# A change to a kernel

A Trainium2 kernel in raw Bass. Each change is traced through the code before it is run; then its result is given, and at the end why.

## The inputs

From the reference program:

~~~python
D_MODEL = 1024
BATCH = 1
SEQ = 128
DEPTH = 2
DEC_BATCH = 1
DEC_SEQ = 128
PAST_LEN = 128
GRID_W = 64
HEAD_DIM = 64
W_GROUP = D_MODEL // 4
H_GDN = W_GROUP // HEAD_DIM
H_RET = W_GROUP // HEAD_DIM
H_NAT = W_GROUP // HEAD_DIM
SC_WIDTH = W_GROUP
GDN_CONV = 3
SC_CONV = 3
CHUNK = 64
WIN_ROWS = 8
WIN_COLS = 16
QBLOCK = 128
ROPE_BASE = 10000.0
N_GROUPS = 4
EXPERTS_PER_GROUP = 8
N_EXPERTS = N_GROUPS * EXPERTS_PER_GROUP
TOP_K = 2
EXPERT_FF = 256
EPS = 1e-6
IN_SIZES = (3 * W_GROUP, W_GROUP, 2 * H_GDN, 2 * H_GDN, 3 * W_GROUP, W_GROUP, 3 * W_GROUP, 3 * SC_WIDTH)
IN_WIDTH = 3 * W_GROUP + W_GROUP + 4 * H_GDN + 4 * W_GROUP + 3 * W_GROUP + 3 * SC_WIDTH
kernel_name = 'hybrid_diffusion_parallel_heads_step'
~~~

The reference program's inputs, by name, type and shape:

~~~text
x_prompt: float32 [1, 128, 1024]
x_sample: float32 [1, 128, 1024]
state_gdn: float32 [1, 2, 2, 4, 64, 64]
state_ret: float32 [1, 2, 2, 4, 64, 64]
cache_nat_k: float32 [1, 2, 128, 4, 64]
cache_nat_v: float32 [1, 2, 128, 4, 64]
c: float32 [1, 1024]
c_ctx: float32 [1024]
ada_w: float32 [2, 1024, 6144]
ada_b: float32 [2, 6144]
norm_mix_w: float32 [2, 1024]
norm_ffn_w: float32 [2, 1024]
w_in: float32 [2, 1024, 3600]
gdn_conv_w: float32 [2, 3, 768]
gdn_a_log: float32 [2, 2, 4]
gdn_dt_bias: float32 [2, 2, 4]
gdn_norm_w: float32 [2, 64]
ret_gamma_logit: float32 [2, 2, 4]
nat_q_norm_w: float32 [2, 64]
nat_k_norm_w: float32 [2, 64]
nat_rpb: float32 [2, 4, 15, 31]
sc_conv_w: float32 [2, 3, 256]
w_out: float32 [2, 1024, 1024]
router_group_w: float32 [2, 1024, 4]
router_group_b: float32 [2, 4]
router_expert_w: float32 [2, 1024, 32]
router_expert_b: float32 [2, 32]
moe_w_gate: float32 [2, 32, 1024, 256]
moe_w_up: float32 [2, 32, 1024, 256]
moe_w_down: float32 [2, 32, 256, 1024]
~~~

## The kernel

This version passes the check below. Parts that the changes do not touch are left out, as marked.

~~~python
import math
from contextlib import ExitStack
import numpy as np
import concourse.bass as bass
from concourse import mybir
F32 = mybir.dt.float32
I32 = mybir.dt.int32
F32R = mybir.dt.float32r
ACT = mybir.ActivationFunctionType
ALU = mybir.AluOpType
AX = mybir.AxisListType
P = 128
D_MODEL, DEPTH = 1024, 2
KT = D_MODEL // P
NS = 2
TOK = NS * P
HEADS, HD = 4, 64
GRID_W, WIN_ROWS, WIN_COLS = 64, 8, 16
N_GROUPS, PER_GROUP, FF = 4, 8, 256
N_EXPERTS = N_GROUPS * PER_GROUP
QUAD, CAP = 4, 32
QUADS = N_EXPERTS // QUAD
PIECES = 4
PIECE_DMAS = (2, 2, 1, 1)
ROUTER = N_GROUPS + N_EXPERTS
EPS = 1e-6
BIG = 1e30
QK_SCALE = HD ** -0.5
LEVELS = 7
RING, SLOT = 4, 6144
ADA_SLOTS, IN_SLOTS, OUT_SLOTS = 8, 5, 3
HEAD_SLOTS = ADA_SLOTS + IN_SLOTS + OUT_SLOTS
ADA_TILES = 6
ADA_FIRST = 3
ADA_UNITS = ADA_TILES * KT
def ada_piece(s, level):
    own = ADA_FIRST + (2 if s == 0 else 4)
    if level < 0:
        return own, 0, 2 * ADA_UNITS // 3
    if level == 0:
        return own, 2 * ADA_UNITS // 3, ADA_UNITS // 3
    if s == 0:
        return ADA_FIRST + 3, (level - 1) * (ADA_UNITS // 6), ADA_UNITS // 6
    return None, 0, 0
def inverse_count(s, level, g, transposed, lowest):
    per_group = 4 * (LEVELS - 1 - lowest) + 2
    if level == LEVELS - 1:
        return s * per_group + per_group - 1 + g
    return s * per_group + 4 * (level - lowest) + 2 * g + 1 + transposed
def head_landed(l, n):
    j = n % RING
    return l * (16 * HEAD_SLOTS // RING + 16 * PIECE_DMAS[j] * QUADS) + 16 * (n // RING + 1)
def piece_landed(l, q, i):
    return l * (16 * HEAD_SLOTS // RING + 16 * PIECE_DMAS[i] * QUADS) + 16 * HEAD_SLOTS // RING + 16 * PIECE_DMAS[i] * (q + 1)
def ada_load(i):
    return i if i < ADA_FIRST else i + IN_SLOTS
def in_load(i):
    return ADA_FIRST + i
def out_load(i):
    return ADA_SLOTS + IN_SLOTS + i
TOKCOLS = 16 + 2 * HEADS * HD
OUT_TILES = (4, 2, 2)
assert HEAD_SLOTS % RING == 0 and PIECES == RING and QUAD * CAP == P and QUAD * SLOT == RING * SLOT
def layout(*parts):
    at, out = 0, {}
    for name, width in parts:
        out[name] = slice(at, at + width)
        at += width
    return out, at
CONST, CONST_W = layout(
    ("ident", P), ("zeros", P), ("ones", P), ("blockones", P), ("upto_f", P), ("upto_b", P),
    ("after_f", P), ("after_b", P), ("rot", P), ("cos", P), ("sin", P), ("lag_f", P), ("lag_b", P),
    ("cross_f", P), ("cross_b", P), ("colmask", GRID_W), ("fold", 2 * ADA_TILES), ("idx", 2), ("prio", PER_GROUP),
    ("levels", 2 * LEVELS * P))
PARAM, PARAM_W = layout(
# ... lines 76 to 79 left out
ARENA, ARENA_W = layout(
# ... lines 81 to 83 left out
GROUP_W = 8 * 512
PER = dict(
# ... lines 86 to 88 left out
    qk_sq=1, qk_mm=1, qk_rs=1, qk_dve=1, pad_act=1, pad_pool=1, gpad_act=1, gpad_pool=1, rope_mm=1, rope_dve=1, rpad_act=1, rpad_pool=1,
    p_hi=12, p_lo=12, zeroed=2, param_dma=16, layer_done=1,
    nat_mm=1, nat_max=1, nat_exp=1, nat_p=1, nat_tr=1, nat_pt=1, nat_o=1, nat_out=1,
    ret_exp=1, ret_mm=1, ret_a=1, ret_kt=1, ret_kd=1, ret_o=1, ret_sf=1, ret_st=1, ret_og=1,
    ret_mean=1, ret_sq=1, ret_var=1, ret_rs=1, ret_out=1,
    vnp_zero=1, gr_mm=8, gr_mask=4, gr_exp=4, gr_dec=4, gcol_mm=2, gcol_exp=2, vt_mm=2, vt_act=2,
    ks_mm=2, z_dve=2, inv_c=28, inv_dmm=28, inv_dev=24, inv_umm=44, inv_upd=52,
    vn_mm=4, vn_dve=4, qd_g=1, qd_mm=1, qd_exp=1, qd_dve=1, kd_dve=1, gs_mm=1, gs_st=1, go_mm=2, go_dve=2,
    gn_sq=1, gn_mm=1, gn_rs=1, gn_out=1,
    out_mm=3, res_dve=3, route_mm=1, route_exp1=1, route_d1=1, route_exp2=1, route_d2=1, route_dve=1,
    h_hi=1, h_lo=1, route_oh=1, ht_mm=4, ht_act=4, rank_mm=1, flag=1, sel=4, selw=4,
    ga_mm=16, ga_act=8, ga_dve=8, st_mm=8, st_act=8, silu=8, act_dve=8, tr_mm=8, act_t=8,
    d_mm=8, y_act=8, y_dve=8, sc_mm=8, piece_mm=32, y_mm=4,
)
def build_trunk(nc, src, dst):
    with ExitStack() as ctx:
        def sb(name, *shape):
            return ctx.enter_context(nc.sbuf_tensor(name, list(shape), F32))
        def two_types(name, *shape):
            with nc.sbuf_tensor(name, list(shape), F32) as plain:
                pass
            rounded = ctx.enter_context(nc.sbuf_tensor(name + "_r", list(shape), F32R))
            return plain, rounded
        with nc.sbuf_tensor("ring_all", [P, RING * SLOT], F32) as ring_all:
            pass
        ring, ring_r = zip(*(two_types(f"ring{j}", P, SLOT) for j in range(RING)))
        xT = sb("xT", P, KT, TOK)
        hT, hT_r = two_types("hT", P, KT, TOK)
# ... lines 117 to 143 left out
        most = ctx.enter_context(nc.sbuf_tensor("most", [P, 1], I32))
        ps = ctx.enter_context(nc.psum_tensor("ps", [P, 8, 512], F32))
        sem = {name: ctx.enter_context(nc.semaphore(name)) for name in PER}
        slot_in = [ctx.enter_context(nc.semaphore(f"slot_in{j}")) for j in range(RING)]
        const_in = ctx.enter_context(nc.semaphore("const_in"))
        cond_in = ctx.enter_context(nc.semaphore("cond_in"))
        cond_zero = ctx.enter_context(nc.semaphore("cond_zero"))
        cond_e = ctx.enter_context(nc.semaphore("cond_silu"))
        state_out = ctx.enter_context(nc.semaphore("state_out"))
        kv_out = ctx.enter_context(nc.semaphore("kv_out"))
        y_out = ctx.enter_context(nc.semaphore("y_out"))
        gen = {name: ctx.enter_context(nc.semaphore("gen_" + name))
               for name in ("go", "in", "gu", "silu", "act", "tr", "t")}
        chain_dve = ctx.enter_context(nc.semaphore("chain_dve"))
        chain_act = ctx.enter_context(nc.semaphore("chain_act"))
        def C(name):
            return const[:, CONST[name]]
        def Q(name):
            return param[:, PARAM[name]]
        def A(name):
            return arena[:, ARENA[name]]
        def bc(ap, *shape):
            return ap.broadcast_to([P, *shape])
# ... lines 167 to 183 left out
        def group(g, part):
            at = g0 + g * GROUP_W + part * 512
            return arena[:, at:at + 512].rearrange("p (h c) -> p h c", h=HEADS)
# ... lines 187 to 189 left out
        qdec = arena[:, tail + 1024:tail + 1536].rearrange("p (g j c) -> p g j c", g=2, j=2)
        assert tail + 1536 <= ARENA_W
        MOE, MOE_W = layout(
            ("norm2", 2048), ("ht", 2 * D_MODEL), ("sel", 2 * N_EXPERTS * CAP), ("selw", 2 * N_EXPERTS * CAP), ("xg", 2 * D_MODEL),
            ("sel_t", 2 * TOK), ("g_silu", FF), ("gat", FF), ("act_t", FF), ("ysb", D_MODEL),
            ("mask", 2 * N_EXPERTS), ("rank", 2 * N_EXPERTS), ("gen_t", 2 * TOK))
        assert MOE_W <= ARENA_W
        def M(name):
            return arena[:, MOE[name]]
        h_lo = hT_r[:]
        ph_hi, pw_hi = (arena_r[:, ARENA["gpad"]].rearrange("p (k t) -> p k t", k=KT),
                        [arena_r[:, at:at + 2048].rearrange("p (k n) -> p k n", k=KT) for at in (ARENA["norm"].start, ARENA["npad"].start)])
        ht = M("ht").rearrange("p (s n) -> p s n", s=2)
        sel, selw = (M(name).rearrange("p (s e c) -> p s e c", s=2, e=N_EXPERTS) for name in ("sel", "selw"))
        sel_cols, selw_cols = (M(name).rearrange("p (s n) -> p s n", s=2) for name in ("sel", "selw"))
        xg = M("xg").rearrange("p (b k c) -> p b k c", b=2, k=KT)
        sel_t = M("sel_t").rearrange("p (b t) -> p b t", b=2)
        g_silu, gat, act_t, ysb = M("g_silu"), M("gat"), M("act_t"), M("ysb")
        mask, rank = (M(name).rearrange("p (s e) -> p s e", s=2) for name in ("mask", "rank"))
        gen_t = M("gen_t").rearrange("p (k t) -> p k t", k=2)
        piece_at = (0, 8192, 16384, 20480)
        def up_gate(i, e, k):
            slot = ring_all[:, piece_at[i]:piece_at[i] + 8192].rearrange("p (e w k n) -> p e w k n", e=QUAD, w=2, k=4)
            return slot[:, e, :, k, :]
        def down_rows(kk, e, half):
            slot = ring_all[:, piece_at[2 + kk]:piece_at[2 + kk] + 4096].rearrange("p (e h n) -> p e h n", e=QUAD, h=2)
            return slot[:, e, half, :]
        norm2 = arena[:, 0:2048]
        nat_s = norm[:, 0:1536]
        nat_t = A("raw")[:, 0:1536]
        ef = arena[:, ARENA["sb"].start:ARENA["sb"].start + 512].rearrange("p (h c) -> p h c", h=HEADS)
        eb = arena[:, ARENA["sb"].start + 512:ARENA["sb"].start + 1024].rearrange("p (h c) -> p h c", h=HEADS)
        qx = arena[:, ARENA["ub"].start:ARENA["ub"].start + 512].rearrange("p (d j c) -> p d j c", d=2, j=2)
        ret_a = norm[:, 0:1024].rearrange("p (s h c) -> p s h c", s=2, h=HEADS)
        ret_kd = norm[:, 1024:1536].rearrange("p (d n) -> p d n", d=2)
        upto = [C("upto_f"), C("upto_b")]
        after = [C("after_f"), C("after_b")]
        s_gdn = Q("s_gdn").rearrange("p (d j c) -> p d j c", d=2, j=2)
        s_ret = Q("s_ret").rearrange("p (d j c) -> p d j c", d=2, j=2)
        ck = Q("ck").rearrange("p (h c) -> p h c", h=HEADS)
        cv = Q("cv").rearrange("p (h c) -> p h c", h=HEADS)
        def bank(b, width=512):
            return ps[:, b, 0:width]
        def heads(ap):
            return ap.rearrange("p (h c) -> p h c", h=HEADS)
        def unit_slot(v):
            return 1 + v // 3, slice(v % 3 * 2 * P, (v % 3 + 1) * 2 * P)
        def tiles768(ap, cols):
            return ap.rearrange("p (k n) -> p k n", k=KT)[:, :, cols]
        def proj_bank(u):
            return (u + 2) % 8
        block = ctx.enter_context(nc.Block())
        def rise(layer, name, n):
            return layer * PER[name] + n
        class Links:
            def __init__(self):
                self.count = 0
            def next(self):
                self.count += 1
                return self.count
            def restart(self):
                self.count = 0
        @block.sync
        def _(sp):
            sp.dma_start(condT, src["condT"]).then_inc(cond_in, 16)
            def ring_in(n, what):
                rows, width = what
                sp.dma_start(ring[n % RING][:, 0:width], rows).then_inc(slot_in[n % RING], 16)
            loads = [None] * HEAD_SLOTS
            for i in range(ADA_SLOTS):
                loads[ada_load(i)] = ("ada_w", i, SLOT, "ada_mm", i + 1)
            for i in range(IN_SLOTS):
                loads[in_load(i)] = ("w_feat", i - 1, SLOT, "proj_mm", 3 * i + 3)
            loads[in_load(0)] = ("w_tok", None, KT * TOKCOLS, "proj_mm", 3)
            for i in range(OUT_SLOTS):
                loads[out_load(i)] = ("w_out", sum(OUT_TILES[:i]) * KT * P, OUT_TILES[i] * KT * P, "out_mm", i + 1)
            def head_slot(l, i):
                name, part, width, _, _ = loads[i]
                if name == "w_tok":
                    return src[name][l], width
                if name == "w_out":
                    return src[name][l][:, part:part + width], width
                return src[name][l, part], width
            def slot_free(l, i):
                if i < HEAD_SLOTS:
                    _, _, _, name, n = loads[i]
                    sp.wait_ge(sem[name], rise(l, name, n))
                else:
                    sp.wait_ge(sem["piece_mm"], rise(l, "piece_mm", i - HEAD_SLOTS + 1))
            def piece_in(i, four):
                to = ring_all[:, piece_at[i]:piece_at[i] + (8192 if i < 2 else 4096)]
                if i < 2:
                    for w in range(2):
                        rows = four[:, :, w * 2048 + i * 1024:w * 2048 + (i + 1) * 1024].rearrange("e p r -> p e r")
                        sp.dma_start(to.rearrange("p (e w r) -> p e w r", e=QUAD, w=2)[:, :, w, :], rows).then_inc(slot_in[i], 16)
                else:
                    rows = four[:, :, 4096 + (i - 2) * D_MODEL:4096 + (i - 1) * D_MODEL].rearrange("e p r -> p e r")
                    sp.dma_start(to.rearrange("p (e r) -> p e r", e=QUAD), rows).then_inc(slot_in[i], 16)
            for l in range(DEPTH):
                for i in range(HEAD_SLOTS):
                    if i >= RING:
                        slot_free(l, i - RING)
                    elif l > 0:
                        last = max(p for p in range(PIECES) if piece_at[p] < (i + 1) * SLOT)
                        slot_free(l - 1, HEAD_SLOTS + N_EXPERTS - PIECES + last)
                    ring_in(i, head_slot(l, i))
                    if l == 0 and i == 0:
                        sp.dma_start(xT[:], src["xT"]).then_inc(const_in, 16)
                        sp.dma_start(const[:], src["const"]).then_inc(const_in, 16)
                    if i == RING - 1:
                        if l > 0:
                            sp.wait_ge(sem["layer_done"], l + 1)
                        sp.dma_start(param[:], src["param"][l]).then_inc(sem["param_dma"], 16)
                for i in range(PIECES):
                    for j in range(piece_at[i] // SLOT, (piece_at[i] + (8192 if i < 2 else 4096) - 1) // SLOT + 1):
                        slot_free(l, HEAD_SLOTS - RING + j)
                    piece_in(i, src["moe"][l, 0:QUAD])
                with sp.Fori(1, QUADS) as turn:
                    e4 = turn * QUAD
                    for i in range(PIECES):
                        sp.wait_ge(sem["piece_mm"], e4 + (l * PER["piece_mm"] + i - PIECES + 1))
                        piece_in(i, src["moe"][l, bass.ds(e4, QUAD)])
            sp.wait_ge(sem["layer_done"], DEPTH + 1)
            sp.dma_start(dst["yT"], xT[:]).then_inc(y_out, 16)
            sp.wait_ge(y_out, 16)
        @block.tensor
        def _(pe):
            mm = nc.tensor.matmul
            def in_slot(l, i):
                pe.wait_ge(slot_in[i % RING], head_landed(l, i))
            with pe.Fori(0, DEPTH) as l:
                pe.wait_ge(cond_e, 1)
                pe.wait_ge(sem["layer_done"], rise(l, "layer_done", 1))
                def ada(i, bank_in, units=range(ADA_UNITS)):
                    if units[0] == 0:
                        in_slot(l, ada_load(i))
                    slot = ring[ada_load(i) % RING][:]
                    for u in units:
                        m, k = divmod(u, KT)
                        lead = 2 * (ADA_TILES - 1 - m)
                        j = 32 * (k % 4)
                        last = mm(ps[j:j + 32, bank_in, 0:P], condp[:, k, lead:lead + 32], slot[:, k * 768 + m * P:k * 768 + (m + 1) * P],
                                  start=u < 4, stop=u >= ADA_UNITS - 4, tile_position=(0, j), skip_group_check=True)
                    if units[-1] == ADA_UNITS - 1:
                        last.then_inc(sem["ada_mm"], 1)
                def ada_transpose(i, bank_out):
                    pe.wait_ge(const_in, 32)
                    pe.wait_ge(sem["ada_row"], rise(l, "ada_row", i + 1))
                    mm(ps[:, bank_out, 0:2 * ADA_TILES], adarow[:], C("fold"),
                       start=True, stop=True).then_inc(sem["ada_tr"], 1)
                def norm_sum(squares, part, bank_in, tiles):
                    pe.wait_ge(sem["norm_sq"], rise(l, "norm_sq", part))
                    for k in tiles:
                        last = mm(bank(bank_in, TOK), C("ones"), squares[:, k * TOK:(k + 1) * TOK], start=k == 0, stop=k == KT - 1)
                    if tiles[-1] == KT - 1:
                        last.then_inc(sem["norm_mm"], 1)
# ... lines 346 to 465 left out
                def half_blocks(out, h, left, right):
                    for c in range(2):
                        part = slice(HD * c, HD * (c + 1))
                        last = mm(ps[part, out, h * P + HD * c:h * P + HD * (c + 1)], left[:, h, part], right[:, h, part],
                                  start=True, stop=True, tile_position=(0, HD * c), skip_group_check=True)
                    return last
# ... lines 472 to 631 left out
                mm(ps[:, 1, 64:96], C("ones"), mask[:, 1], start=False, stop=True).then_inc(sem["rank_mm"], 1)
                def piece_here(q, i):
                    pe.wait_ge(slot_in[i], piece_landed(l, q, i))
                def gather(q):
                    pe.wait_ge(sem["sel"], rise(l, "sel", q // 2 + 1))
                    for half in range(2):
                        for k in range(4):
                            for s in range(NS):
                                at = (4 * half + k) * P
                                last = mm(ps[:, 5 + half, k * P:(k + 1) * P], ht[:, s, at:at + P], sel_cols[:, s, q * P:(q + 1) * P],
                                          start=s == 0, stop=s == 1)
                        last.then_inc(sem["ga_mm"], 1)
                def weights_turned(q):
                    pe.wait_ge(sem["selw"], rise(l, "selw", q // 2 + 1))
                    if q > 0:
                        pe.wait_ge(sem["st_act"], rise(l, "st_act", q))
                    for s in range(NS):
                        last = nc.tensor.transpose(ps[:, 7, TOK + s * P:TOK + (s + 1) * P], selw_cols[:, s, q * P:(q + 1) * P], ident)
                    last.then_inc(sem["st_mm"], 1)
                def gate_up(q):
                    pe.wait_ge(sem["ga_act"], rise(l, "ga_act", q + 1))
                    pe.wait_ge(sem["ga_dve"], rise(l, "ga_dve", q + 1))
                    for i in range(2):
                        piece_here(q, i)
                        for k in range(4):
                            for e in range(QUAD):
                                rows = slice(CAP * e, CAP * (e + 1))
                                last = mm(ps[rows, 4, :].rearrange("p (w n) -> p w n", w=2), xg[:, q % 2, 4 * i + k, rows], up_gate(i, e, k),
                                          start=i + k == 0, stop=i == 1 and k == 3, tile_position=(0, CAP * e), skip_group_check=True)
                        last.then_inc(sem["piece_mm"], 1)
                def down(q):
                    for kk in range(2):
                        piece_here(q, 2 + kk)
                        for half in range(2):
                            for e in range(QUAD):
                                rows = slice(CAP * e, CAP * (e + 1))
                                last = mm(ps[rows, 5 + half, :], act_t[:, kk * P + CAP * e:kk * P + CAP * (e + 1)], down_rows(kk, e, half),
                                          start=kk == 0, stop=kk == 1, tile_position=(0, CAP * e), skip_group_check=True)
                            if kk == 1 and half == 0:
                                last.then_inc(sem["d_mm"], 1)
                        last.then_inc(sem["piece_mm"], 1)
                def scatter(q):
                    for f in range(KT):
                        if f == 0:
                            pe.wait_ge(sem["y_act"], rise(l, "y_act", q + 1))
                            pe.wait_ge(sem["st_act"], rise(l, "st_act", q + 1))
                        if f == 4:
                            pe.wait_ge(sem["y_dve"], rise(l, "y_dve", q + 1))
                        last = mm(ps[:, f // 2, (f % 2) * TOK:(f % 2 + 1) * TOK], ysb[:, f * P:(f + 1) * P], sel_t[:, q % 2, :],
                                  start=q == 0 and f % 2 == 0, stop=q == QUADS - 1, skip_group_check=True)
                        if q == QUADS - 1 and f % 2:
                            last.then_inc(sem["y_mm"], 1)
                    if q < QUADS - 1:
                        last.then_inc(sem["sc_mm"], 1)
                pe.wait_ge(const_in, 32)
                pe.wait_ge(sem["flag"], rise(l, "flag", 1))
                fullest = pe.value_load(most[0:1, 0:1], min_val=0, max_val=TOK)
                with pe.If(fullest < CAP + 1):
                    pe.wait_ge(sem["ht_act"], rise(l, "ht_act", 4))
                    gather(0)
                    weights_turned(0)
                    for q in range(QUADS):
                        gate_up(q)
                        if q < QUADS - 1:
                            gather(q + 1)
                            weights_turned(q + 1)
                        pe.wait_ge(sem["act_dve"], rise(l, "act_dve", q + 1))
                        pe.wait_ge(sem["st_act"], rise(l, "st_act", min(q + 2, QUADS)))
                        for kk in range(2):
                            last = nc.tensor.transpose(ps[:, 7, kk * P:(kk + 1) * P], gat[:, kk * P:(kk + 1) * P], ident)
                        last.then_inc(sem["tr_mm"], 1)
                        pe.wait_ge(sem["act_t"], rise(l, "act_t", q + 1))
                        if q < QUADS - 1:
                            pe.wait_ge(sem["ga_act"], rise(l, "ga_act", q + 2))
                            pe.wait_ge(sem["ga_dve"], rise(l, "ga_dve", q + 2))
                        down(q)
                        scatter(q)
                    pe.sem_inc(sem["sc_mm"], 1)
                with pe.Else():
                    pe.wait_ge(sem["ht_act"], rise(l, "ht_act", 4))
                    pe.wait_ge(sem["selw"], rise(l, "selw", 4))
                    for q in range(QUADS - 1):
                        for i in range(PIECES):
                            piece_here(q, i)
                            pe.sem_inc(sem["piece_mm"], 1)
                    for i in range(PIECES):
                        piece_here(QUADS - 1, i)
                    pe.sem_inc(gen["go"], 1)
                    for b in range(4):
                        mm(bank(b), C("zeros"), const[:, 0:512], start=True, stop=True, skip_group_check=True)
                    w_gu = ring[0][:, 0:4096].rearrange("p (w k n) -> p k w n", w=2, k=KT)
                    w_d = ring[0][:, 4096:6144].rearrange("p (k n) -> p k n", k=2)
                    with pe.Fori(0, N_EXPERTS) as e:
                        pe.wait_ge(gen["in"], 16)
                        pe.sem_clear(gen["in"])
                        for s in range(NS):
                            for k in range(KT):
                                last = mm(bank(4 + s).rearrange("p (w n) -> p w n", w=2), hT[:, k, s * P:(s + 1) * P], w_gu[:, k],
# ... lines 730 to 732 left out
                        for s in range(NS):
                            for kk in range(2):
                                last = nc.tensor.transpose(ps[:, 7, kk * TOK + s * P:kk * TOK + (s + 1) * P],
                                                           xg[:, s, kk, :], ident)
                        last.then_inc(gen["tr"], 1)
                        pe.wait_ge(gen["t"], e + 1)
                        for f in range(KT):
                            for kk in range(2):
                                last = mm(ps[:, f // 2, (f % 2) * TOK:(f % 2 + 1) * TOK], w_d[:, kk, f * P:(f + 1) * P], gen_t[:, kk, :],
                                          start=False, stop=True, skip_group_check=True)
                        last.then_inc(gen["go"], 1)
                    pe.wait_ge(gen["go"], N_EXPERTS + 1)
                    for name in gen:
                        pe.sem_clear(gen[name])
                    pe.sem_inc(sem["piece_mm"], PIECES)
# ... lines 748 to 750 left out
        def _(act):
# ... lines 752 to 756 left out
            with act.Fori(0, DEPTH) as l:
# ... lines 758 to 760 left out
                def square_sums():
                    at = 0
                    for i, tiles in enumerate(OUT_TILES):
                        act.wait_ge(sem["res_dve"], rise(l, "res_dve", i + 1))
                        go(norm2[:, at * TOK:(at + tiles) * TOK], xT[:, at:at + tiles, :].rearrange("p k t -> p (k t)"),
                           ACT.Square).then_inc(sem["norm_sq"], 1)
                        at += tiles
                def inverse_rms(n):
                    act.wait_ge(sem["norm_mm"], rise(l, "norm_mm", n))
                    go(rstd[:], bank(1 if n == 1 else 5, TOK), ACT.Ln, bias=EPS, scale=1.0 / D_MODEL).then_inc(chain_act, 1)
                    act.wait_ge(chain_act, links.next())
                    go(rstd[:], rstd[:], ACT.Exp, scale=-0.5).then_inc(sem["norm_rs"], 1)
                def modulate(n):
                    act.wait_ge(sem["h_scaled"], rise(l, "h_scaled", n + 1))
                    which, sh = (0, 0) if n == 1 else (1, 24)
                    for k in range(4):
                        for s in range(NS):
                            t = hT[:, k, s * P:(s + 1) * P]
                            last = go(t, t, ACT.Identity, bias=adaT[:, sh + k, s:s + 1], scale=scale1[:, which, k, s:s + 1])
                    last.then_inc(sem["h_act"], 1)
                def ada_rows(i, bank_in):
                    act.wait_ge(sem["ada_mm"], rise(l, "ada_mm", i + 1))
                    if i > 0:
                        act.wait_ge(sem["ada_tr"], rise(l, "ada_tr", i))
                    go(adarow[:], ps[:, bank_in, 0:P], ACT.Copy).then_inc(sem["ada_row"], 1)
# ... lines 786 to 793 left out
                def unit_high(v):
                    i, cols = unit_slot(v)
                    if v % 3 == 0:
                        n = in_load(i)
                        act.wait_ge(slot_in[n % RING], head_landed(l, n))
                    if v > 1:
                        act.wait_ge(sem["proj_mm"], rise(l, "proj_mm", v + 2))
                    go(pw_hi[v % 2], tiles768(ring[in_load(i) % RING][:], cols), ACT.Copy).then_inc(sem["p_hi"], 1)
                def copy_unit(u, out, how=ACT.Copy):
                    act.wait_ge(sem["proj_mm"], rise(l, "proj_mm", u + 1))
                    go(out, bank(proj_bank(u)), how).then_inc(sem["proj_act"], 1)
# ... lines 805 to 923 left out
                links.restart()
                def gathered(q):
                    act.wait_ge(sem["ga_mm"], rise(l, "ga_mm", 2 * q + 1))
                    go(xg[:, q % 2, 0:4, :].rearrange("p k c -> p (k c)"), bank(5), ACT.Copy).then_inc(sem["ga_act"], 1)
                    act.wait_ge(sem["st_mm"], rise(l, "st_mm", q + 1))
                    go(sel_t[:, q % 2, :], ps[:, 7, TOK:2 * TOK], ACT.Copy).then_inc(sem["st_act"], 1)
                act.wait_ge(const_in, 32)
                act.wait_ge(sem["flag"], rise(l, "flag", 1))
                fullest = act.value_load(most[0:1, 0:1], min_val=0, max_val=TOK)
                with act.If(fullest < CAP + 1):
                    gathered(0)
                    for q in range(QUADS):
                        act.wait_ge(sem["piece_mm"], rise(l, "piece_mm", PIECES * q + 2))
                        go(g_silu, bank(4, FF), ACT.Silu).then_inc(sem["silu"], 1)
                        if q < QUADS - 1:
                            gathered(q + 1)
                        act.wait_ge(sem["d_mm"], rise(l, "d_mm", q + 1))
                        if q > 0:
                            act.wait_ge(sem["sc_mm"], rise(l, "sc_mm", q))
                        go(ysb[:, 0:512], bank(5), ACT.Copy).then_inc(sem["y_act"], 1)
                with act.Else():
                    with act.Fori(0, N_EXPERTS) as e:
                        act.wait_ge(gen["go"], e + 1)
                        act.dma_start(ring[0][:], src["moe"].rearrange("l e p n -> (l e) p n")[bass.ds(l * N_EXPERTS + e, 1)].rearrange("o p n -> (o p) n"))\
                           .then_inc(gen["in"], 16)
                        for s in range(NS):
                            act.wait_ge(gen["gu"], e * 2 + (s + 1))
                            go(xg[:, s, 2:4, :].rearrange("p k c -> p (k c)"), bank(4 + s, FF), ACT.Silu).then_inc(gen["silu"], 1)
                    for name in ("ga_act", "st_act", "silu", "y_act"):
                        act.sem_inc(sem[name], PER[name])
        @block.vector
        def _(dve):
            V = nc.vector
            tt, ts, stt, copy = V.tensor_tensor, V.tensor_scalar, V.scalar_tensor_tensor, V.tensor_copy
            V.memset(natm[:], 0.0).then_inc(sem["layer_done"], 1)
            dve.wait_ge(const_in, 32)
            with dve.Fori(0, DEPTH) as l:
                links = Links()
                dve.wait_ge(sem["layer_done"], rise(l, "layer_done", 1))
# ... lines 963 to 966 left out
                def ada_columns(i, bank_out):
                    dve.wait_ge(sem["ada_tr"], rise(l, "ada_tr", i + 1))
                    m = slice(ADA_TILES * i, ADA_TILES * (i + 1))
                    tt(adaT[:, m, :], ps[:, bank_out, 0:2 * ADA_TILES].rearrange("p (m s) -> p m s", s=NS),
                       bc(Q("ada_b")[:, m].unsqueeze(2), ADA_TILES, NS), ALU.add).then_inc(sem["ada_dve"], 1)
                def norm_scale(n, at, name):
                    return stt(scale1[:, n], adaT[:, at:at + KT, :], 1.0, bc(Q(name).unsqueeze(2), KT, NS), ALU.add, ALU.mult)
# ... lines 974 to 1006 left out
                dve.wait_ge(chain_dve, links.next())
                stt(spa, spx, -1.0, spx, ALU.mult, ALU.max).then_inc(sem["sp_in"], 1)
                dve.wait_ge(sem["h_hi"], rise(l, "h_hi", 1))
                tt(h_lo, hT[:], ph_hi, ALU.subtract).then_inc(sem["h_lo"], 1)
                def unit_low(v):
                    dve.wait_ge(sem["p_hi"], rise(l, "p_hi", v + 1))
                    i, cols = unit_slot(v)
                    tt(tiles768(ring_r[in_load(i) % RING][:], cols), tiles768(ring[in_load(i) % RING][:], cols), pw_hi[v % 2],
                       ALU.subtract).then_inc(sem["p_lo"], 1)
                def conv_tap(tap, out, inp, taps, tiles):
                    for m in range(tiles):
                        k = taps[:, 3 * m + tap:3 * m + tap + 1]
                        t = inp[:, m, :, tap:tap + P]
                        o = out(m)
                        last = ts(o, t, k, None, ALU.mult) if tap == 0 else stt(o, t, k, o, ALU.mult, ALU.add)
                    return last
# ... lines 1023 to 1034 left out
                dve.wait_ge(sem["sp_act"], rise(l, "sp_act", 1))
                stt(spx, spx, 0.0, spe, ALU.max, ALU.add).then_inc(chain_dve, 1)
                dve.wait_ge(chain_dve, links.next())
                stt(gdec[:], spx[:, 0:16].rearrange("p (s n) -> p s n", s=2), -1.0, bc(nega[:].unsqueeze(1), 2, 8), ALU.mult, ALU.mult)
# ... lines 1039 to 1085 left out
                dve.wait_ge(chain_dve, links.next())
                V.tensor_reduce(natm[:], nat_s.rearrange("p (n k) -> p n k", k=P), AX.X, ALU.max).then_inc(chain_dve, 1)
                dve.wait_ge(chain_dve, links.next())
                tt(natm[:, 4:8], natm[:, 4:8], natm[:, 8:12], ALU.max).then_inc(chain_dve, 1)
                dve.wait_ge(chain_dve, links.next())
                ts(natm[:, 0:8], natm[:, 0:8], -1.0, None, ALU.mult).then_inc(sem["nat_max"], 1)
# ... lines 1092 to 1121 left out
                def states(out, first):
                    for i in range(2):
                        lo = slice(64 * i, 64 * i + 64)
                        last = copy(out[lo], ps[lo, first:first + 2, :].rearrange("p d (j n) -> p d j n", j=2)[:, :, :, 192 * i:192 * i + HD])
                    return last
# ... lines 1127 to 1217 left out
                def residual(gate, tiles):
                    for f in tiles:
                        for s in range(NS):
                            t = xT[:, f, s * P:(s + 1) * P]
                            last = stt(t, ps[:, f // 2, (f % 2) * TOK + s * P:(f % 2) * TOK + (s + 1) * P],
                                       adaT[:, gate + f, s:s + 1], t, ALU.mult, ALU.add)
                    return last
# ... lines 1225 to 1239 left out
                dve.wait_ge(chain_dve, links.next())
                V.tensor_reduce(gm, rt[:, :, 0:4], AX.X, ALU.max).then_inc(chain_dve, 1)
                dve.wait_ge(chain_dve, links.next())
                tt(gd, rt[:, :, 0:4], bc(gm.unsqueeze(2), 2, 4), ALU.subtract).then_inc(chain_dve, 1)
                dve.wait_ge(chain_dve, links.next())
                stt(tmp4, gd, 0.0, bc(prio4.unsqueeze(1), 2, 4), ALU.is_ge, ALU.mult).then_inc(sem["route_d1"], 1)
                dve.wait_ge(sem["route_d1"], rise(l, "route_d1", 1))
                V.tensor_reduce(pick, tmp4, AX.X, ALU.max).then_inc(chain_dve, 1)
                dve.wait_ge(chain_dve, links.next())
                tt(oh4, tmp4, bc(pick.unsqueeze(2), 2, 4), ALU.is_equal).then_inc(chain_dve, 1)
# ... lines 1250 to 1256 left out
                for n, (m, oh) in enumerate(((m1, oh1), (m2, oh2))):
                    V.tensor_reduce(m, els, AX.X, ALU.max).then_inc(chain_dve, 1)
                    dve.wait_ge(chain_dve, links.next())
                    for s in range(NS):
                        last = stt(tmp8[:, s], els[:, s], m[:, s:s + 1], prio8, ALU.is_equal, ALU.mult)
                    last.then_inc(chain_dve, 1)
                    dve.wait_ge(chain_dve, links.next())
                    V.tensor_reduce(pick, tmp8, AX.X, ALU.max).then_inc(chain_dve, 1)
                    dve.wait_ge(chain_dve, links.next())
                    tt(oh, tmp8, bc(pick.unsqueeze(2), 2, PER_GROUP), ALU.is_equal).then_inc(chain_dve, 1)
                    dve.wait_ge(chain_dve, links.next())
                    if n == 0:
                        stt(els, oh1, -BIG, els, ALU.mult, ALU.add).then_inc(chain_dve, 1)
                        dve.wait_ge(chain_dve, links.next())
                tt(e2, m2, m1, ALU.subtract).then_inc(sem["route_d2"], 1)
                tt(c8, oh1, oh2, ALU.add).then_inc(chain_dve, 1)
                dve.wait_ge(chain_dve, links.next())
# ... lines 1274 to 1280 left out
                dve.wait_ge(sem["route_exp2"], rise(l, "route_exp2", 1))
                ts(tw, e2, 1.0, None, ALU.add).then_inc(chain_dve, 1)
                dve.wait_ge(chain_dve, links.next())
                V.reciprocal(tw, tw).then_inc(chain_dve, 1)
                dve.wait_ge(chain_dve, links.next())
                tt(tw, tw, gw, ALU.mult).then_inc(chain_dve, 1)
                dve.wait_ge(chain_dve, links.next())
                tt(e2, e2, tw, ALU.mult).then_inc(chain_dve, 1)
                dve.wait_ge(chain_dve, links.next())
                tt(oh1, oh1, bc(tw.unsqueeze(2), 2, PER_GROUP), ALU.mult)
                tt(oh2, oh2, bc(e2.unsqueeze(2), 2, PER_GROUP), ALU.mult).then_inc(chain_dve, 1)
                dve.wait_ge(chain_dve, links.next())
                tt(c8, oh1, oh2, ALU.add).then_inc(chain_dve, 1)
# ... lines 1294 to 1302 left out
                for g in range(N_GROUPS):
# ... lines 1304 to 1306 left out
                    tt(sel[:, :, eight, :], bc(C("cross_f")[:, 0:CAP].unsqueeze(1).unsqueeze(1), 2, PER_GROUP, CAP),
                       bc(rank[:, :, eight].unsqueeze(3), 2, PER_GROUP, CAP), ALU.is_equal).then_inc(sem["sel"], 1)
                def gathered(q):
                    dve.wait_ge(sem["ga_mm"], rise(l, "ga_mm", 2 * q + 2))
                    copy(xg[:, q % 2, 4:8, :].rearrange("p k c -> p (k c)"), bank(6)).then_inc(sem["ga_dve"], 1)
                fullest = dve.value_load(most[0:1, 0:1], min_val=0, max_val=TOK)
                with dve.If(fullest < CAP + 1):
                    gathered(0)
                    for q in range(QUADS):
# ... lines 1316 to 1320 left out
                        copy(act_t, bank(7, FF)).then_inc(sem["act_t"], 1)
                        dve.wait_ge(sem["piece_mm"], rise(l, "piece_mm", PIECES * (q + 1)))
                        if q > 0:
                            dve.wait_ge(sem["sc_mm"], rise(l, "sc_mm", q))
                        copy(ysb[:, 512:1024], bank(6)).then_inc(sem["y_dve"], 1)
                with dve.Else():
                    with dve.Fori(0, N_EXPERTS) as e:
                        for s in range(NS):
                            dve.wait_ge(gen["silu"], e * 2 + (s + 1))
                            stt(xg[:, s, 0:2, :].rearrange("p k c -> p (k c)"), ps[:, 4 + s, FF:2 * FF], comb_flat[:, bass.ds(e + s * N_EXPERTS, 1)],
                                xg[:, s, 2:4, :].rearrange("p k c -> p (k c)"), ALU.mult, ALU.mult).then_inc(gen["act"], 1)
                        dve.wait_ge(gen["tr"], e + 1)
                        copy(gen_t.rearrange("p k t -> p (k t)"), bank(7)).then_inc(gen["t"], 1)
                    for name in ("ga_dve", "act_dve", "act_t", "y_dve"):
                        dve.sem_inc(sem[name], PER[name])
                for f in range(0, KT, 2):
                    dve.wait_ge(sem["y_mm"], rise(l, "y_mm", f // 2 + 1))
                    last = residual(40, range(f, f + 2))
                last.then_inc(sem["layer_done"], 1)
        @block.gpsimd
        def _(pool):
            G = nc.gpsimd
# ... lines 1343 to 1412 left out
def constants():
# ... lines 1414 to 1416 left out
    def put(name, a):
        c[:, CONST[name]] = a
# ... lines 1419 to 1426 left out
    half = HD // 4
# ... lines 1428 to 1440 left out
    put("colmask", np.tile(np.where(inside, 0.0, -BIG), (P // GRID_W, 1)))
# ... lines 1442 to 1451 left out
def kernel(x_prompt, x_sample, state_gdn, state_ret, cache_nat_k, cache_nat_v, c, c_ctx,
# ... lines 1453 to 1458 left out
    A = np.asarray
    def feat(a):
        a = A(a)
        return np.swapaxes(a.reshape(*a.shape[:-1], -1, P), -1, -2)
    def rows(a):
        a = A(a)
        return np.moveaxis(a.reshape(*a.shape[:-2], -1, P, a.shape[-1]), -3, -2)
# ... lines 1466 to 1482 left out
    moe = np.concatenate([rows(moe_w_gate).reshape(DEPTH, N_EXPERTS, P, -1), rows(moe_w_up).reshape(DEPTH, N_EXPERTS, P, -1),
                          rows(moe_w_down).reshape(DEPTH, N_EXPERTS, P, -1)], -1)
    par = np.zeros((DEPTH, P, PARAM_W), np.float32)
    def put(name, a):
        par[:, :, PARAM[name]] = a
    def everywhere(a):
        return np.broadcast_to(A(a).reshape(DEPTH, 1, -1), (DEPTH, P, A(a)[0].size))
    def pair(a):
        return np.concatenate([A(a), A(a)], 1)[:, :, None]
    put("norm_mix", feat(norm_mix_w))
# ... lines 1493 to 1529 left out
    src = {n: nc.dram_tensor(f"in_{n}", list(a.shape), F32, kind="ExternalInput").ap() for n, a in arrays.items()}
    outs = dict(yT=(P, KT, TOK), nkT=(DEPTH, P, 2, P), nv=(DEPTH, P, 2, 2, HD), s_ret=(DEPTH, P, 4 * HD), s_gdn=(DEPTH, P, 4 * HD))
    dst = {n: nc.dram_tensor(f"out_{n}", list(shape), F32, kind="ExternalOutput").ap() for n, shape in outs.items()}
# ... lines 1533 to 1535 left out
    def state(a):
        return np.asarray(a).reshape(DEPTH, 2, HD, 2, 2, HD).transpose(0, 3, 4, 1, 2, 5).reshape(1, DEPTH, 2, HEADS, HD, HD)
# ... lines 1538 to 1542 left out
~~~

## The check

Each version is built for the chip and then run in the instruction-level simulator with its race detector on. The run must end, and the outputs must be finite and agree with the reference within bounds. A version can fail by a data race, a semaphore race, a deadlock, NaN or inf, wrong values, a read of memory that it has not written, or a refusal by the build. The simulator fills memory that was never written with NaN and refuses most reads of bytes that still belong to an earlier tile. The race detector takes semaphore waits and drains, with what follows from them, as order. Queue order serves between TensorE's matmuls and transposes, except in the row-tile case below; on another engine it does not order a compute instruction's write after an earlier compute instruction's read, whatever the distance. It also counts as data races, when nothing orders them, two engines on one PSUM bank and 32-partition quadrant, reads included; two matmuls from different row tiles of one tiling mode into one bank and quadrant; and two Pool instructions in which different Q7 cores both read or both write the same 16 partitions, the cores being counted from each operand's start partition. A wait on an engine's compute instruction covers its earlier compute instructions. Most reads of SBUF or PSUM bytes last written under another tensor's name are refused, padding included.

## Change 1, to the kernel above

~~~diff
--- before.py
+++ after.py
@@ -20,8 +20,9 @@
 N_EXPERTS = N_GROUPS * PER_GROUP
 QUAD, CAP = 4, 32
 QUADS = N_EXPERTS // QUAD
-PIECES = 4
-PIECE_DMAS = (2, 2, 1, 1)
+GATE_UP, DOWN, DOWN_LAST = 0, 3, 2
+PIECES = 2
+PIECE_LANDINGS = {GATE_UP: 2 * QUADS, DOWN: QUADS, DOWN_LAST: 1}
 ROUTER = N_GROUPS + N_EXPERTS
 EPS = 1e-6
 BIG = 1e30
@@ -47,11 +48,13 @@
     if level == LEVELS - 1:
         return s * per_group + per_group - 1 + g
     return s * per_group + 4 * (level - lowest) + 2 * g + 1 + transposed
+def slot_base(l, j):
+    return l * (16 * HEAD_SLOTS // RING + 16 * PIECE_LANDINGS.get(j, 0))
 def head_landed(l, n):
-    j = n % RING
-    return l * (16 * HEAD_SLOTS // RING + 16 * PIECE_DMAS[j] * QUADS) + 16 * (n // RING + 1)
+    return slot_base(l, n % RING) + 16 * (n // RING + 1)
 def piece_landed(l, q, i):
-    return l * (16 * HEAD_SLOTS // RING + 16 * PIECE_DMAS[i] * QUADS) + 16 * HEAD_SLOTS // RING + 16 * PIECE_DMAS[i] * (q + 1)
+    turns = {GATE_UP: 2 * (q + 1), DOWN: q + 1, DOWN_LAST: 1}[i]
+    return slot_base(l, i) + 16 * HEAD_SLOTS // RING + 16 * turns
 def ada_load(i):
     return i if i < ADA_FIRST else i + IN_SLOTS
 def in_load(i):
@@ -60,7 +63,7 @@
     return ADA_SLOTS + IN_SLOTS + i
 TOKCOLS = 16 + 2 * HEADS * HD
 OUT_TILES = (4, 2, 2)
-assert HEAD_SLOTS % RING == 0 and PIECES == RING and QUAD * CAP == P and QUAD * SLOT == RING * SLOT
+assert HEAD_SLOTS % RING == 0 and QUAD * CAP == P and QUAD * SLOT == RING * SLOT
 def layout(*parts):
     at, out = 0, {}
     for name, width in parts:
@@ -98,7 +101,7 @@
     out_mm=3, res_dve=3, route_mm=1, route_exp1=1, route_d1=1, route_exp2=1, route_d2=1, route_dve=1,
     h_hi=1, h_lo=1, route_oh=1, ht_mm=4, ht_act=4, rank_mm=1, flag=1, sel=4, selw=4,
     ga_mm=16, ga_act=8, ga_dve=8, st_mm=8, st_act=8, silu=8, act_dve=8, tr_mm=8, act_t=8,
-    d_mm=8, y_act=8, y_dve=8, sc_mm=8, piece_mm=32, y_mm=4,
+    d_mm=8, y_act=8, y_dve=8, sc_mm=8, piece_mm=PIECES * QUADS, y_mm=4,
 )
 def build_trunk(nc, src, dst):
     with ExitStack() as ctx:
@@ -207,13 +210,13 @@
         g_silu, gat, act_t, ysb = M("g_silu"), M("gat"), M("act_t"), M("ysb")
         mask, rank = (M(name).rearrange("p (s e) -> p s e", s=2) for name in ("mask", "rank"))
         gen_t = M("gen_t").rearrange("p (k t) -> p k t", k=2)
-        piece_at = (0, 8192, 16384, 20480)
-        def up_gate(i, e, k):
-            slot = ring_all[:, piece_at[i]:piece_at[i] + 8192].rearrange("p (e w k n) -> p e w k n", e=QUAD, w=2, k=4)
+        piece_at = {GATE_UP: slice(0, QUAD * 4096), DOWN: slice(QUAD * 4096, QUAD * SLOT)}
+        def up_gate(e, k):
+            slot = ring_all[:, piece_at[GATE_UP]].rearrange("p (e w k n) -> p e w k n", e=QUAD, w=2, k=KT)
             return slot[:, e, :, k, :]
         def down_rows(kk, e, half):
-            slot = ring_all[:, piece_at[2 + kk]:piece_at[2 + kk] + 4096].rearrange("p (e h n) -> p e h n", e=QUAD, h=2)
-            return slot[:, e, half, :]
+            slot = ring_all[:, piece_at[DOWN]].rearrange("p (e k h n) -> p e k h n", e=QUAD, k=2, h=2)
+            return slot[:, e, kk, half, :]
         norm2 = arena[:, 0:2048]
         nat_s = norm[:, 0:1536]
         nat_t = A("raw")[:, 0:1536]
@@ -276,22 +279,22 @@
                     sp.wait_ge(sem[name], rise(l, name, n))
                 else:
                     sp.wait_ge(sem["piece_mm"], rise(l, "piece_mm", i - HEAD_SLOTS + 1))
-            def piece_in(i, four):
-                to = ring_all[:, piece_at[i]:piece_at[i] + (8192 if i < 2 else 4096)]
-                if i < 2:
-                    for w in range(2):
-                        rows = four[:, :, w * 2048 + i * 1024:w * 2048 + (i + 1) * 1024].rearrange("e p r -> p e r")
-                        sp.dma_start(to.rearrange("p (e w r) -> p e w r", e=QUAD, w=2)[:, :, w, :], rows).then_inc(slot_in[i], 16)
-                else:
-                    rows = four[:, :, 4096 + (i - 2) * D_MODEL:4096 + (i - 1) * D_MODEL].rearrange("e p r -> p e r")
-                    sp.dma_start(to.rearrange("p (e r) -> p e r", e=QUAD), rows).then_inc(slot_in[i], 16)
+            gate_up_to = ring_all[:, piece_at[GATE_UP]].rearrange("p (e r) -> p e r", e=QUAD)
+            down_to = ring_all[:, piece_at[DOWN]].rearrange("p (e r) -> p e r", e=QUAD)
+            def gate_up_in(four, pair):
+                e2 = slice(2 * pair, 2 * pair + 2)
+                sp.dma_start(gate_up_to[:, e2, :], four[e2, :, 0:4096].rearrange("e p r -> p e r")).then_inc(slot_in[GATE_UP], 16)
+            def down_in(four):
+                sp.dma_start(down_to, four[:, :, 4096:SLOT].rearrange("e p r -> p e r")).then_inc(slot_in[DOWN], 16)
+            def down_half_in(four, kk, piece):
+                half = slice(kk * D_MODEL, (kk + 1) * D_MODEL)
+                sp.dma_start(down_to[:, :, half], four[:, :, 4096:SLOT][:, :, half].rearrange("e p r -> p e r")).then_inc(slot_in[piece], 16)
             for l in range(DEPTH):
                 for i in range(HEAD_SLOTS):
                     if i >= RING:
                         slot_free(l, i - RING)
                     elif l > 0:
-                        last = max(p for p in range(PIECES) if piece_at[p] < (i + 1) * SLOT)
-                        slot_free(l - 1, HEAD_SLOTS + N_EXPERTS - PIECES + last)
+                        slot_free(l - 1, HEAD_SLOTS + (QUADS - 1) * PIECES + int(piece_at[DOWN].start < (i + 1) * SLOT))
                     ring_in(i, head_slot(l, i))
                     if l == 0 and i == 0:
                         sp.dma_start(xT[:], src["xT"]).then_inc(const_in, 16)
@@ -300,15 +303,25 @@
                         if l > 0:
                             sp.wait_ge(sem["layer_done"], l + 1)
                         sp.dma_start(param[:], src["param"][l]).then_inc(sem["param_dma"], 16)
-                for i in range(PIECES):
-                    for j in range(piece_at[i] // SLOT, (piece_at[i] + (8192 if i < 2 else 4096) - 1) // SLOT + 1):
-                        slot_free(l, HEAD_SLOTS - RING + j)
-                    piece_in(i, src["moe"][l, 0:QUAD])
-                with sp.Fori(1, QUADS) as turn:
-                    e4 = turn * QUAD
-                    for i in range(PIECES):
-                        sp.wait_ge(sem["piece_mm"], e4 + (l * PER["piece_mm"] + i - PIECES + 1))
-                        piece_in(i, src["moe"][l, bass.ds(e4, QUAD)])
+                four = src["moe"][l, 0:QUAD]
+                slot_free(l, HEAD_SLOTS - RING)
+                slot_free(l, HEAD_SLOTS - RING + 1)
+                gate_up_in(four, 0)
+                slot_free(l, HEAD_SLOTS - RING + 2)
+                gate_up_in(four, 1)
+                slot_free(l, HEAD_SLOTS - RING + 3)
+                down_in(four)
+                for q in range(1, QUADS):
+                    four = src["moe"][l, q * QUAD:(q + 1) * QUAD]
+                    sp.wait_ge(sem["piece_mm"], rise(l, "piece_mm", PIECES * (q - 1) + 1))
+                    gate_up_in(four, 0)
+                    gate_up_in(four, 1)
+                    sp.wait_ge(sem["piece_mm"], rise(l, "piece_mm", PIECES * q))
+                    if q < QUADS - 1:
+                        down_in(four)
+                    else:
+                        down_half_in(four, 0, DOWN)
+                        down_half_in(four, 1, DOWN_LAST)
             sp.wait_ge(sem["layer_done"], DEPTH + 1)
             sp.dma_start(dst["yT"], xT[:]).then_inc(y_out, 16)
             sp.wait_ge(y_out, 16)
@@ -651,17 +664,19 @@
                 def gate_up(q):
                     pe.wait_ge(sem["ga_act"], rise(l, "ga_act", q + 1))
                     pe.wait_ge(sem["ga_dve"], rise(l, "ga_dve", q + 1))
-                    for i in range(2):
-                        piece_here(q, i)
-                        for k in range(4):
-                            for e in range(QUAD):
-                                rows = slice(CAP * e, CAP * (e + 1))
-                                last = mm(ps[rows, 4, :].rearrange("p (w n) -> p w n", w=2), xg[:, q % 2, 4 * i + k, rows], up_gate(i, e, k),
-                                          start=i + k == 0, stop=i == 1 and k == 3, tile_position=(0, CAP * e), skip_group_check=True)
-                        last.then_inc(sem["piece_mm"], 1)
+                    piece_here(q, GATE_UP)
+                    for k in range(KT):
+                        for e in range(QUAD):
+                            rows = slice(CAP * e, CAP * (e + 1))
+                            last = mm(ps[rows, 4, :].rearrange("p (w n) -> p w n", w=2), xg[:, q % 2, k, rows], up_gate(e, k),
+                                      start=k == 0, stop=k == KT - 1, tile_position=(0, CAP * e), skip_group_check=True)
+                    last.then_inc(sem["piece_mm"], 1)
                 def down(q):
                     for kk in range(2):
-                        piece_here(q, 2 + kk)
+                        if kk == 0:
+                            piece_here(q, DOWN)
+                        elif q == QUADS - 1:
+                            piece_here(q, DOWN_LAST)
                         for half in range(2):
                             for e in range(QUAD):
                                 rows = slice(CAP * e, CAP * (e + 1))
@@ -669,7 +684,7 @@
                                           start=kk == 0, stop=kk == 1, tile_position=(0, CAP * e), skip_group_check=True)
                             if kk == 1 and half == 0:
                                 last.then_inc(sem["d_mm"], 1)
-                        last.then_inc(sem["piece_mm"], 1)
+                    last.then_inc(sem["piece_mm"], 1)
                 def scatter(q):
                     for f in range(KT):
                         if f == 0:
@@ -711,10 +726,10 @@
                     pe.wait_ge(sem["ht_act"], rise(l, "ht_act", 4))
                     pe.wait_ge(sem["selw"], rise(l, "selw", 4))
                     for q in range(QUADS - 1):
-                        for i in range(PIECES):
+                        for i in (GATE_UP, DOWN):
                             piece_here(q, i)
                             pe.sem_inc(sem["piece_mm"], 1)
-                    for i in range(PIECES):
+                    for i in (GATE_UP, DOWN, DOWN_LAST):
                         piece_here(QUADS - 1, i)
                     pe.sem_inc(gen["go"], 1)
                     for b in range(4):
@@ -933,7 +948,7 @@
                 with act.If(fullest < CAP + 1):
                     gathered(0)
                     for q in range(QUADS):
-                        act.wait_ge(sem["piece_mm"], rise(l, "piece_mm", PIECES * q + 2))
+                        act.wait_ge(sem["piece_mm"], rise(l, "piece_mm", PIECES * q + 1))
                         go(g_silu, bank(4, FF), ACT.Silu).then_inc(sem["silu"], 1)
                         if q < QUADS - 1:
                             gathered(q + 1)
~~~

### Trace

1. Hunks in order.
- Constants: `PIECES` 4→2; `GATE_UP, DOWN, DOWN_LAST = 0, 3, 2` name `slot_in` indices; `PIECE_LANDINGS` = {0:16, 3:8, 2:1}.
- `slot_base`, `head_landed`, `piece_landed`: wait targets on `slot_in`.
- Assert: `PIECES == RING` dropped.
- `PER`: `piece_mm` 32→16.
- `piece_at`, `up_gate`, `down_rows`: views of `ring_all`.
- SP: three load helpers, release of ring slots for layer 1, unrolled loop over q.
- PE `gate_up`, `down`: waits, loop shape, `piece_mm` increments.
- PE Else: increments and waits for two pieces plus `DOWN_LAST`.
- ACT: wait before Silu becomes `PIECES * q + 1`.

2. `slot_in` totals per layer. HEAD_SLOTS is 8+5+3 = 16, so each ring semaphore gets 4 head loads, 64. slot_in[0]: two DMAs a turn over 8 turns, 256, total 320; `slot_base` gives 64+16·16 = 320. slot_in[3]: seven `down_in` plus `down_half_in(four, 0, DOWN)`, 128, total 192; the formula gives 64+16·8. slot_in[2]: one, total 80; formula 64+16. slot_in[1]: `.get(1, 0)` gives 64, and no piece increments it. All four agree, so layer 1 starts at the right bases.

3. Piece targets. GATE_UP: q=0 is 64+32 = 96, q=3 is 64+128 = 192, q=7 is 320. DOWN: q=0 is 80, q=3 is 128, q=7 is 192. DOWN_LAST: 80. Can a target be reached with a DMA still partly in flight? Both gate-up DMAs of one turn share slot_in[0], and the Trainium skill warns that two DMAs in flight on one semaphore can fill each other's count. Here the wait is for the sum of both (+32), and the next turn's DMAs are issued only after `piece_mm` 2(q-1)+1, which PE posts after that wait. No third DMA can contribute.

4. First-turn boundary on each semaphore. `slot_free(l, 12)` waits for `ada_mm` 8, since `ada_load(7)` = 12; PE's wait for head load 12 (64) precedes that. Slots 13, 14, 15 are the out loads and wait for `out_mm` 1, 2, 3, behind PE's use of those loads. The printed SP side starts `DOWN` only after 15 and the DOWN_LAST DMA only at q=7. Head targets therefore cannot be met by piece increments. The `in_slot` calls for the out loads lie in left-out PE lines; the diff leaves them alone.

5. Bytes of the first turn. Pair 0 covers columns 0–8191, ring slots 0 and 1; slots 12 and 13 freed. Pair 1 covers 8192–16383, slots 1 and 2; 14 also freed. Down covers 16384–24575, slots 2 and 3; 15 also freed. Each DMA follows the frees of all the slots it overlaps.

6. Contents and shapes. One `moe` row is gate 8·256, up 8·256, down 2·1024 = 6144. `gate_up_in` copies 0:4096 per expert, order (w k n). `up_gate` factors 16384 as e=4, w=2, k=8, n=256: a [P,2,256] operand against output `(w n)` of 512. `down_rows` factors 8192 as e=4, k=2, h=2, n=512, matching row order kk·1024+half·512+n. `down_half_in` takes kk·1024 columns on both sides, [128,4,1024]. The destinations keep partitions in dim 0 and the last dim contiguous. Write and read are both under `ring_all`. The contraction index `xg[:, q % 2, k, rows]` walks k 0..7, the old `4 * i + k`, with start at k=0 and stop at k=7.

7. `piece_mm` on PE. gate_up(q) posts 2q+1 on its last matmul. In `down`, the dedented `last.then_inc(sem["piece_mm"], 1)` fires after kk=1, half=1, posting 2q+2; `d_mm` sits on the half 0 matmul, a different instruction. Layer total is 16 = PER.

8. SP turns. q=1 waits 1 (gate_up(0)), loads gate-up, waits 2 (down(0)), loads down. q=4 waits 7, then 8. q=7 waits 13, then 14, then two halves. Could this cycle? PE reaches gate_up(q) after down(q-1), whose weights SP issued in the previous trip. SP's second wait needs only that down. No cycle. Overwrites follow the matmuls that read the old weights, and those followed the landing of the old DMA.

9. Consumers. ACT waits 2q+1, so bank 4 is finished before Silu; had it kept +2 it would wait for down(q), but the line changed. DVE waits `PIECES * (q + 1)` = 2q+2 before reading bank 6, which is all of down(q). The DVE lines 1316–1320 are left out; they are unchanged and are not guessed at.

10. Is kk=1 read unwaited for q<7? `down_in` brings both halves in one DMA and the `DOWN` wait counts it whole. At q=7, kk=0 waits slot_in[3] at 192 and kk=1 takes `piece_here(q, DOWN_LAST)`, slot_in[2] at 80. Both halves are covered.

11. Layer 1 heads. n = 14+int(16384 < (i+1)·6144)+1: i=0 and 1 give 15, i=2 and 3 give 16. Slots 0 and 1 end at 12288, inside gate-up, free after gate_up(7). Slot 2 ends at 18432 and slot 3 lies in down, free after down(7), by which time PE has waited for DOWN_LAST too. Head increments on slots 0, 2 and 3 thus follow PE's final piece waits on them.

12. Else branch. q 0..6 posts 2 each, 14; SP's q=7 needs 14. PE then waits for GATE_UP, DOWN and DOWN_LAST before `gen["go"]`, so ACT's DMA into `ring[0]` follows every piece write. The final `sem_inc` of `PIECES` reaches 16, after the last use of `ring[0]`, and releases SP.

13. PSUM. Bank 4 tiles stay at row 0, column 32e, one quadrant each; banks 5 and 6 keep their `y_act`, `y_dve`, `ga_act`, `ga_dve` waits. On PE, removed waits were only the second gate-up piece and the per-turn second down piece, both folded into whole-landing waits.

14. Weighing: no fault found. The riskiest new access is kk=1 of down(7), in its own DMA on a semaphore shared with head loads; `piece_here(q, DOWN_LAST)` with target 80 per layer closes it. The forecast is a pass, with the remaining doubt in the unprinted lines.

Verdict before the run: it passes the check (chance of passing: 91 in 100).

### Result

The version passed the check.

## Why change 1 passed

A near version failed with a semaphore race:

~~~text
SemaphoreRace: PE (I-3289) waits for semaphore $222 slot_in1 >= 192, which can be met by SP (I-125) (incremented it to 192) and also by SP (I-130) (incremented it to 208): on hardware the wait may pass after either.
~~~

From that version to this one (the hunks that bear on the fault; 3 others are left out):

~~~diff
--- before.py
+++ after.py
@@ -21,7 +21,7 @@
 QUAD, CAP = 4, 32
 QUADS = N_EXPERTS // QUAD
-GATE_UP, DOWN, DOWN_LAST = 0, 1, 2
+GATE_UP, DOWN, DOWN_LAST = 0, 3, 2
 PIECES = 2
-PIECE_DMAS = (2, 1)
+PIECE_LANDINGS = {GATE_UP: 2 * QUADS, DOWN: QUADS, DOWN_LAST: 1}
 ROUTER = N_GROUPS + N_EXPERTS
 EPS = 1e-6
@@ -50,10 +50,9 @@
     return s * per_group + 4 * (level - lowest) + 2 * g + 1 + transposed
 def slot_base(l, j):
-    pieces = PIECE_DMAS[j] * QUADS if j < PIECES else int(j == DOWN_LAST)
-    return l * (16 * HEAD_SLOTS // RING + 16 * pieces)
+    return l * (16 * HEAD_SLOTS // RING + 16 * PIECE_LANDINGS.get(j, 0))
 def head_landed(l, n):
     return slot_base(l, n % RING) + 16 * (n // RING + 1)
 def piece_landed(l, q, i):
-    turns = 1 if i == DOWN_LAST else PIECE_DMAS[i] * (q + 1)
+    turns = {GATE_UP: 2 * (q + 1), DOWN: q + 1, DOWN_LAST: 1}[i]
     return slot_base(l, i) + 16 * HEAD_SLOTS // RING + 16 * turns
 def ada_load(i):
@@ -296,6 +295,5 @@
                         slot_free(l, i - RING)
                     elif l > 0:
-                        last = max(p for p in range(PIECES) if piece_at[p] < (i + 1) * SLOT)
-                        slot_free(l - 1, HEAD_SLOTS + (QUADS - 1) * PIECES + last)
+                        slot_free(l - 1, HEAD_SLOTS + (QUADS - 1) * PIECES + int(piece_at[DOWN].start < (i + 1) * SLOT))
                     ring_in(i, head_slot(l, i))
                     if l == 0 and i == 0:
~~~

The place that could most easily break is the turn from layer 0 to layer 1, where head loads raise the semaphores that still count the last pieces. A head load is released by the bytes it overwrites: i=0 and 1 wait for `piece_mm` 15, posted by `gate_up(7)`; i=2 and 3 wait for 16, posted by `down(7)`.

The near version had `DOWN = 1`. Its last DOWN target is 64 + 16·8 = 192. Head load 1 of layer 1 overwrites only gate-up columns, so it may go at 15 and bring `slot_in1` to 208 before PE makes the DOWN wait in `down(7)`, and nothing orders its increment after the landing of the last DOWN load. That fits "SP (I-125) (incremented it to 192)" and "SP (I-130) (incremented it to 208)"; that I-3289 is that wait in the main branch is likely.

`GATE_UP, DOWN, DOWN_LAST = 0, 3, 2` prevents it. Head loads 3 and 2, which share semaphores with DOWN and DOWN_LAST, need `piece_mm` 16, posted after both waits. Head load 0 needs 15, posted after the last GATE_UP wait. `slot_in[1]` gets no pieces. The near version's `piece_at` is not printed; with starts 0 and 16384, as here, its release line gives the same values.

The deciding rule, that on a semaphore raised only by DMAs, as `slot_in1` here, an increment which a wait does not count must be ordered after that wait or after the increments it counts, fits the message. The Trainium skill's DMA page gives the hardware ground: two DMAs in flight on one semaphore can fill each other's count.

The trace in hindsight. The forecast was right. Step 11 decided it: it derives 15, 15, 16, 16 and concludes "Head increments on slots 0, 2 and 3 thus follow PE's final piece waits on them", the order the near version lacked for `slot_in1`. Step 2 adds that nothing but head loads raises `slot_in[1]`. Step 14 singles out DOWN_LAST, while the near run shows the fault struck DOWN's sharing with a head load; step 11 covers both. Step 4 left the PE `in_slot` calls for the out loads unprinted, and step 9 the DVE lines; the pass settles both for the simulator. No chip run is shown.

To carry over. When load pieces are merged or moved onto semaphores that other loads also use, check for each semaphore that the next load to increment it is released only after the consumer's last wait on the earlier count, or after the landings which that wait counts, not merely after the bytes it overwrites are free.
